# A change to a kernel

A Trainium2 kernel in raw Bass for eight cores. Each change is traced through the code before it is run; then its result is given, and at the end why.

## The inputs

From the reference program:

~~~python
D_MODEL = 1024
BATCH = 2
SEQ = 8192
DEPTH = 2
N_MEM = 256
D_A = D_MODEL // 2
D_B = D_MODEL // 2
A_KERNEL = 31
B_KERNEL = 3
D_EVEN_IN = 2 * D_A + 3 * D_B
CHUNK = 128
C_GROUPS = 8
D_C = D_MODEL
C_GROUP_DIM = D_C // C_GROUPS
XA_HEADS = 4
XA_HEAD_DIM = D_MODEL // XA_HEADS
D_FF = ((8 * D_MODEL // 3 + 255) // 256) * 256
N_EVEN = (DEPTH + 1) // 2
N_ODD = DEPTH // 2
RMS_EPS = 1e-6
LN_EPS = 1e-5
kernel_name = 'hybrid_conv_sgu_memxattn_encoder'
def setup_inputs(seed: int = 0) -> dict:
    key = jax.random.key(seed)
    ks = iter(jax.random.split(key, 40))
    def nrm(shape, scale):
        return jax.random.normal(next(ks), shape, jnp.float32) * scale
    def gain(shape):
        return 1.0 + 0.1 * jax.random.normal(next(ks), shape, jnp.float32)
    D = D_MODEL
    return {
        'x': nrm((BATCH, SEQ, D), 1.0),
        'mem': nrm((BATCH, N_MEM, D), 1.0),
        'g_mix': gain((DEPTH, D)),
        'g_xattn': gain((DEPTH, D)),
        'g_mem': gain((DEPTH, D)),
        'g_ffn': gain((DEPTH, D)),
        'g_final': gain((D,)),
        'ev_w_in': nrm((N_EVEN, D, D_EVEN_IN), D ** -0.5),
        'ev_a_conv_w': nrm((N_EVEN, A_KERNEL, D_A), A_KERNEL ** -0.5),
        'ev_a_conv_b': nrm((N_EVEN, D_A), 0.02),
        'ev_a_ln_g': gain((N_EVEN, D_A)),
        'ev_a_ln_b': nrm((N_EVEN, D_A), 0.02),
        'ev_b_conv_w': nrm((N_EVEN, B_KERNEL, D_B), B_KERNEL ** -0.5),
        'ev_b_conv_b': nrm((N_EVEN, D_B), 0.02),
        'ev_w_out': nrm((N_EVEN, D_A + D_B, D), (D_A + D_B) ** -0.5),
        'od_w_in': nrm((N_ODD, D, 2 * D_C), D ** -0.5),
        'od_c_ln_g': gain((N_ODD, D_C)),
        'od_c_ln_b': nrm((N_ODD, D_C), 0.02),
        'od_w_s': nrm((N_ODD, C_GROUPS, CHUNK, CHUNK), CHUNK ** -0.5),
        'od_b_s': gain((N_ODD, C_GROUPS, CHUNK)),
        'od_w_out': nrm((N_ODD, D_C, D), D_C ** -0.5),
        'xa_w_q': nrm((DEPTH, D, D), D ** -0.5),
        'xa_w_k': nrm((DEPTH, D, D), D ** -0.5),
        'xa_w_v': nrm((DEPTH, D, D), D ** -0.5),
        'xa_w_o': nrm((DEPTH, D, D), D ** -0.5),
        'ffn_w_gate': nrm((DEPTH, D, D_FF), D ** -0.5),
        'ffn_w_up': nrm((DEPTH, D, D_FF), D ** -0.5),
        'ffn_w_down': nrm((DEPTH, D_FF, D), D_FF ** -0.5),
    }
~~~

## The kernel

This version passes the check below. Parts that the changes do not touch are left out, as marked.

~~~python
import numpy as np
import concourse.bass as bass
import concourse.mybir as mybir
from concourse.bass_utils import run_bass_kernel_spmd
F32 = mybir.dt.float32
BF16 = mybir.dt.bfloat16
AF = mybir.ActivationFunctionType
ALU = mybir.AluOpType
NCORES = 8
D = 1024
KC = 8
SEQ = 8192
TCORE = 2048
TH = 1024
NHALF = 2
TT = 512
NTT = TH // TT
HALO = 16
XROWS = TH + 2 * HALO
# ... lines 20 to 27 stand in the diff
SB_LIMIT = 229376
V_GMIX, V_GXA, V_GMEM, V_GFFN, V_GFIN = 0, 16, 32, 48, 64
V_CAB, V_LAG, V_LAB, V_CBW, V_CBB, V_LCG, V_LCB, NV = 72, 104, 136, 168, 180, 184, 192, 200
NPH = 8
CPB = 128 // NPH
NG = 512 // CPB
# ... lines 34 to 45 stand in the diff
    def __init__(self, items):
        self.items = items
        self.i = 0
    def next(self):
        it = self.items[self.i % len(self.items)]
        self.i += 1
        return it
class Prog:
    ENGS = ("pe", "act", "dve", "pool", "sp")
    def __init__(self):
        self.streams = {e: [] for e in self.ENGS}
        self.dma_cnt = {}
        self.final_dma = set()
# ... lines 59 to 64 stand in the diff
                deps[id(s.w)] = s.w
        for s in writes:
            if s.w is not None:
                deps[id(s.w)] = s.w
            for r in s.r.values():
                deps[id(r)] = r
        for s in reads:
            s.r[eng if dma is None else ("dma", id(o))] = o
        for s in writes:
            s.w = o
            s.r = {}
        deps.pop(id(o), None)
        o.deps = []
        for d in deps.values():
            if d.dma is None and dma is None and d.eng == "pe" and eng == "pe":
                continue
            o.deps.append(d)
            if d.dma is None:
                d.need_inc = True
        if dma is not None:
            self.dma_cnt[dma] = self.dma_cnt.get(dma, 0) + 16
            o.dma_val = self.dma_cnt[dma]
        self.streams[eng].append(o)
        return o
# ... lines 89 to 99 left out
    def emit(self, nc, block, esem, dsem):
        def make(name):
            ops = self.streams[name]
            def body(e):
                waited = {}
                for o in ops:
                    need = {}
                    for d in o.deps:
                        if d.dma is not None:
                            key, val, h = ("d", d.dma), d.dma_val, dsem[d.dma]
                        else:
                            key, val, h = ("e", d.eng, d.idx[0]), d.idx[1], esem[(d.eng, d.idx[0])]
                        if need.get(key, (0, None))[0] < val:
                            need[key] = (val, h)
                    for key, (val, h) in need.items():
                        if key[0] == "e":
                            later = [k for k in waited if k[0] == "e" and k[1] == key[1] and k[2] > key[2]]
                            if later:
                                continue
                        if waited.get(key, 0) < val:
                            e.wait_ge(h, val)
                            waited[key] = val
                    ins = o.fn(e)
                    if o.dma is not None:
                        ins.then_inc(dsem[o.dma], 16)
# ... lines 125 to 135 left out
class Buf:
    __slots__ = ("t", "slot", "dma")
    def __init__(self, t, slot, dma=None):
        self.t = t
        self.slot = slot
        self.dma = dma
class Builder:
    def __init__(self):
        self.nc = bass.Bass("TRN2", target_bir_lowering=False)
        self.P = Prog()
        self.off = SB_BASE
        self.bank_i = 0
        self.ws_i = 0
# ... lines 149 to 152 left out
        self.diag_done = False
# ... lines 154 to 156 left out
    def sb(self, name, shape, dtype):
        sz = 4 if dtype == F32 else 2
        n = 1
        for s in shape[1:]:
            n *= s
        off = (self.off + 31) // 32 * 32
        t = self.nc.alloc_sbuf_tensor_at(name, list(shape), dtype, offset=off)
        self.off = off + n * sz
        assert self.off <= SB_LIMIT, (name, self.off)
        return t
    def _declare_dram(self):
        nc = self.nc
        def din(name, shape):
            return nc.dram_tensor(name, list(shape), F32, kind="ExternalInput").ap()
        self.x_in = din("x_in", [NHALF, D, XROWS])
        self.mem = din("mem", [D, NMEM])
        self.vecs = din("vecs", [128, NV])
# ... lines 174 to 179 stand in the diff
        self.ev_w_out = din("ev_w_out", [D, D])
        self.od_w_in = din("od_w_in", [D, 2048])
        self.od_w_out = din("od_w_out", [D, D])
        self.xa_w = {n: din("xa_w_" + n, [2, D, D]) for n in "qkvo"}
        self.ffn_w_gate = din("ffn_w_gate", [2, D, DFF])
        self.ffn_w_up = din("ffn_w_up", [2, D, DFF])
        self.ffn_w_down = din("ffn_w_down", [2, DFF, D])
        self.out = nc.dram_tensor("out", [D, TCORE], F32, kind="ExternalOutput").ap()
# ... lines 188 to 195 stand in the diff
        self.hTh_s = [S(f"hTh{k}") for k in range(KC)]
        self.nTh = self.sb("nTh", [128, KC, 2 * HALO], BF16)
        self.nTh_s = [S(f"nTh{k}") for k in range(KC)]
# ... lines 199 to 204 left out
        self.wt = self.sb("wt", [128, NG * NSH * NPH], BF16)
        self.wt_s = S("wt")
        self.mask = self.sb("mask", [128, CPB], BF16)
        self.mask32 = self.sb("mask32", [128, CPB], F32)
        self.mask_s = S("mask")
# ... lines 210 to 221 stand in the diff
        self.t32 = Ring([Buf(self.sb(f"t32_{i}", [128, TT], F32), S(f"t32_{i}")) for i in range(4)])
        self.memnT = self.sb("memnT", [128, 2, KC, NMEM], BF16)
        self.memnT_s = [S("memnT0"), S("memnT1")]
        self.sgb = self.sb("sgb", [128, 8, 128], F32)
        self.sgb_s = S("sgb")
        self.small = self.sb("small", [128, 16], F32)
        self.small_s = S("small")
# ... lines 229 to 264 stand in the diff
        self.y_s = [[S(f"y{k}_{t}") for t in range(NTT)] for k in range(KC)]
        self.v_ln = self.sb("v_ln", [128, 8, D], BF16)
        self.v_ln_s = [S(f"v_ln{c}") for c in range(8)]
        u_end = max(u_end, self.off)
        self.off = u0
        self.vg4 = self.sb("vg4", [128, 4, D], F32)
        self.vg4_s = [S(f"vg4_{c}") for c in range(4)]
        self.off = u0
        self.qT = self.sb("qT", [128, KC, TH], BF16)
        self.qT_s = [[S(f"qT{k}_{t}") for t in range(NTT)] for k in range(KC)]
        self.oT = self.sb("oT", [128, KC, TH], BF16)
        self.oT_s = [[S(f"oT{k}_{t}") for t in range(NTT)] for k in range(KC)]
        self.pT = Ring([Buf(self.sb(f"pT{i}", [128, 2, TT], BF16), S(f"pT{i}")) for i in range(2)])
        self.kT = self.sb("kT", [128, KC, NMEM], BF16)
        self.kT_s = [S(f"kT{m}") for m in range(KC)]
        self.vv = self.sb("vv", [128, 2, D], BF16)
        self.vv_s = [S(f"vv{m}") for m in range(2)]
        u_end = max(u_end, self.off)
        self.off = u0
        self.hid = self.sb("hid", [128, FC, TH], BF16)
        self.hid_s = [[S(f"hid{f}_{t}") for t in range(NTT)] for f in range(FC)]
        u_end = max(u_end, self.off)
        self.off = u_end
        self.union_slot = S("union")
        self.ps = [nc.alloc_psum_tensor(f"ps{i}", [128, TT], F32) for i in range(8)]
        self.ps_s = [S(f"ps{i}") for i in range(8)]
    def bank(self):
        for _ in range(16):
            b = self.bank_i % 8
            self.bank_i += 1
            if b in self.reserved:
                continue
            sl = self.ps_s[b]
            if sl.w is not None and not sl.r:
                continue
            return b
        raise RuntimeError("no free PSUM bank")
    def push(self, key, fn, lag=2):
        self.dq.append((fn, key, self.tickc + lag))
# ... lines 304 to 309 left out
    def want(self, key):
        while any(e[1] == key for e in self.dq):
            self.dq.pop(0)[0]()
# ... lines 313 to 321 left out
    def norm_job(self, key, src_k, src_s, n, gcol, dst_k, dst_s):
        P = self.P
        st = {"b": None, "cnt": 0, "r": None}
        def sq(k):
            if st["b"] is None:
                st["b"] = self.bank()
                self.reserved.add(st["b"])
            b = st["b"]
            ps = self.ps[b]
            first, last = st["cnt"] == 0, st["cnt"] == KC - 1
            st["cnt"] += 1
            q = self.sqr.next()
            P.add("act", lambda e: e.activation(out=q.t[:, 0:n], in_=src_k(k), func=AF.Square),
                  reads=[src_s[k]], writes=[q.slot])
            P.add("pe", lambda e: e.matmul(ps[:, 0:n], lhsT=self.ones[:, :], rhs=q.t[:, 0:n], start=first, stop=last),
                  reads=[q.slot, self.ones_s], writes=[self.ps_s[b]])
# ... lines 338 to 350 left out
        j.key, j.sq, j.rstd, j.scale, j.st = key, sq, rstd, scale, st
# ... lines 352 to 356 left out
    def push_finish(self, j, lag):
        self.push(j.key, j.rstd, lag)
        for k in range(0, KC, 2):
            self.push(j.key, lambda k=k: (j.scale(k), j.scale(k + 1)), lag)
    def main_job(self, h, tt, gcol):
        hb, hs = self.htile(h, tt)
        sl = slice(tt * TT, (tt + 1) * TT)
        return self.norm_job(("n", tt), lambda k: hb[:, k, :], hs, TT,
                             gcol, lambda k: self.nT[:, k, sl], [self.nT_s[k][tt] for k in range(KC)])
    def final_job(self, h, tt):
# ... lines 367 to 373 stand in the diff
        hb, hs = self.htile(h, tt)
        c0 = h * TH + tt * TT
        def piece(k):
            j.scale(k)
            j.scale(k + 1)
            self.P.add("sp", lambda e: e.dma_start(
                out=self.out[k * 128:(k + 2) * 128, c0:c0 + TT].rearrange("(k p) c -> p k c", p=128),
                in_=hb[:, k:k + 2, :]), reads=[hs[k], hs[k + 1]], dma=f"os{k // 2}_{h}{tt}")
            self.P.final_dma.add(f"os{k // 2}_{h}{tt}")
        for k in range(0, KC, 2):
            self.push(j.key, lambda k=k: piece(k), 1)
    def union_switch(self, new_slots):
        pass
    def mm_group(self, b, pairs, n, reads, split=None):
        ps = self.ps[b]
        out = ps[:, 0:n] if split is None else ps[:, 0:n].rearrange("p (a b) -> p a b", a=split)
        np_ = len(pairs)
        def fn(e):
            ins = None
            for i, (l, r) in enumerate(pairs):
                ins = e.matmul(out, lhsT=l, rhs=r, start=(i == 0), stop=(i == np_ - 1))
            return ins
        o = self.P.add("pe", fn, reads=reads, writes=[self.ps_s[b]])
# ... lines 397 to 410 stand in the diff
        if extra_sub is not None:
            self.P.add("dve", lambda e: e.tensor_scalar(out=t.t[:, 0:n], in0=ps[:, 0:n], scalar1=scale, scalar2=eps,
                                                        op0=ALU.mult, op1=ALU.add),
                       reads=[self.ps_s[b]], writes=[t.slot])
# ... lines 415 to 435 left out
    def linear(self, slab, slab_s, mloc, kc, rhs_k, rhs_s, n, split=None):
        b = self.bank()
        pairs = [(slab[:, k, mloc * 128:(mloc + 1) * 128], rhs_k(k)) for k in range(kc)]
        self.mm_group(b, pairs, n, reads=[slab_s] + list(rhs_s), split=split)
        return b
    def tok(self, t):
        return lambda k, tt: t[:, k, tt * TT:(tt + 1) * TT]
    def residual_add(self, b, m, tt, phased=False):
        hb, hs = self.htile(self.h, tt)
        h, ps = hb[:, m, :], self.ps[b][:, :]
        if phased:
            h = h.rearrange("p (m q) -> p m q", q=NPH)
# ... lines 448 to 473 stand in the diff
            block(sl1[0], sl1[1], 1, 512, 1)
        else:
            for s_ in range(D // 128):
# ... lines 477 to 484 stand in the diff
        P.add("sp", lambda e: e.dma_start(out=self.vec[:, :], in_=self.vecs), writes=[self.vec_s], dma="vec")
        P.add("pool", lambda e: e.memset(self.ident[:, :], 0.0), writes=[self.ident_s])
# ... lines 487 to 504 left out
        P = self.P
# ... lines 506 to 510 left out
    def setup_ws(self, half):
        P = self.P
        if half == 0:
            P.add("pool", lambda e: e.dma_start(out=self.w_sT[:, :, :], in_=self.od_w_s), writes=[self.w_sT_s],
                  dma="w_s")
        b2 = self.bank()
        ps2 = self.ps[b2]
        P.add("pe", lambda e: e.matmul(ps2[:, :], lhsT=self.ones[:, :], rhs=self.w_sT[:, half * 4:(half + 1) * 4, :],
                                       start=True, stop=True),
              reads=[self.w_sT_s, self.ones_s], writes=[self.ps_s[b2]])
        for gl in range(4):
            g = half * 4 + gl
            P.add("dve", lambda e, g=g, gl=gl: e.scalar_tensor_tensor(
# ... lines 524 to 538 stand in the diff
            P.add("pool", lambda e, j=j: e.tensor_tensor(
                out=self.diagB[:, j, :, :],
# ... lines 541 to 543 left out
    def setup_mem(self):
        ms = [self.mst_s] * KC
        jobs = [self.norm_job("setup", lambda k: self.mst[:, k, :], ms, NMEM, V_GMEM + l * 8,
# ... lines 547 to 551 left out
        for k in range(KC):
            self.push("setup", lambda k=k: (j0.scale(k), j1.scale_with(j0, k)), 6)
    def x_dma(self, h, tt):
        hb, hs = self.htile(h, tt)
        for k in range(0, KC, 2):
            self.P.add("sp", lambda e, k=k: e.dma_start(
# ... lines 558 to 569 stand in the diff
    def load_halo(self):
        jh = self.norm_job("halo", lambda k: self.hTh[:, k, :], self.hTh_s, 2 * HALO, V_GMIX,
                           lambda k: self.nTh[:, k, :], self.nTh_s)
        for k in range(KC):
            self.push("halo", lambda k=k: jh.sq(k), 1)
        self.push_finish(jh, 1)
    def l0_mixer(self):
        P = self.P
        W = self.ev_w_in
        tiles = [(tt, TT) for tt in range(NTT)] + [(-1, 2 * HALO)]
        def rhs_of(tt):
            if tt >= 0:
                self.want(("n", tt))
                sl = slice(tt * TT, (tt + 1) * TT)
                return (lambda k: self.nT[:, k, sl]), [self.nT_s[k][tt] for k in range(KC)]
            self.want("halo")
# ... lines 586 to 601 stand in the diff
        for tt, n in tiles:
            self.tick_n = 3 if tt == 0 else 2
            for j in range(4):
                rk, rs = rhs_of(tt)
                bv = self.linear(svs[j // 2][0], svs[j // 2][1], j % 2, KC, rk, rs, n)
                bg = self.linear(sgs[j // 2][0], sgs[j // 2][1], j % 2, KC, rk, rs, n)
# ... lines 608 to 616 left out
                for m0, w, i0 in pieces:
                    P.add("dve", lambda e, t=t, bv=bv, j=j, m0=m0, w=w, i0=i0: e.tensor_tensor(
                        out=self.a_ext[:, j, :, m0:m0 + w],
                        in0=self.ps[bv][:, i0:i0 + w * NPH].rearrange("p (m q) -> p q m", q=NPH),
                        in1=t.t[:, i0:i0 + w * NPH].rearrange("p (m q) -> p q m", q=NPH), op=ALU.mult),
                        reads=[self.ps_s[bv], t.slot], writes=[self.a_ext_s[j]])
# ... lines 623 to 637 stand in the diff
                bc = self.linear(sc, sc_s, j, KC, rk, rs, n)
                t = self.t32.next()
                P.add("act", lambda e, t=t, bh=bh, n=n: e.activation(out=t.t[:, 0:n], in_=self.ps[bh][:, 0:n],
                                                                     func=AF.Copy),
                      reads=[self.ps_s[bh]], writes=[t.slot])
                pieces = [(1 + tt * TT, 0, TT)] if tt >= 0 else [(0, HALO - 1, 1), (1 + TH, HALO, 1)]
                for o0, i0, w in pieces:
                    P.add("dve", lambda e, t=t, bc=bc, o0=o0, i0=i0, w=w: e.tensor_tensor(
                        out=self.b_ext[:, j, o0:o0 + w], in0=self.ps[bc][:, i0:i0 + w],
                        in1=t.t[:, i0:i0 + w], op=ALU.mult),
                        reads=[self.ps_s[bc], t.slot], writes=[self.b_ext_s[j]])
        def conv(j):
            for x in range(2):
# ... lines 651 to 668 stand in the diff
                    op=ALU.add), reads=[self.ps_s[b], self.vec_s], writes=[self.ac_s[q]])
                src = self.ac[:, 4 * q:4 * q + 4, :].rearrange("p a b -> p (a b)")
                for i, (ring, f) in enumerate(((self.acb, AF.Copy), (self.sqa, AF.Square))):
                    u = ring.next()
                    P.add("act", lambda e, u=u, f=f, src=src: e.activation(out=u.t[:, :], in_=src, func=f),
                          reads=[self.ac_s[q]], writes=[u.slot])
# ... lines 675 to 690 left out
        mr, rstd = self.rsr.next(), self.rsr.next()
# ... lines 692 to 696 left out
        P.add("dve", lambda e: e.tensor_tensor(out=t2.t[:, 0:ML], in0=mr.t[:, 0:ML], in1=mr.t[:, 0:ML],
                                               op=ALU.mult), reads=[mr.slot], writes=[t2.slot])
        P.add("dve", lambda e: e.scalar_tensor_tensor(out=t1.t[:, 0:ML], in0=t1.t[:, 0:ML], scalar=LN_EPS,
                                                      in1=t2.t[:, 0:ML], op0=ALU.add, op1=ALU.subtract),
              reads=[t1.slot, t2.slot], writes=[t1.slot])
        P.add("act", lambda e: e.activation(out=t2.t[:, 0:ML], in_=t1.t[:, 0:ML], func=AF.Ln),
# ... lines 703 to 714 stand in the diff
                P.add("act", lambda e, g=g: e.activation(
                    out=self.yP[:, g, :], in_=self.ac[:, g, :], func=AF.Silu,
                    scale=self.vec[:, V_LAG + g:V_LAG + g + 1], bias=self.vec[:, V_LAB + g:V_LAB + g + 1]),
                    reads=[self.ac_s[q], self.vec_s], writes=[self.yP_s[q // 2]])
# ... lines 719 to 723 left out
        for tt in range(NTT):
            for j in range(4):
                bcv = self.bank()
                pairs = [(self.diagB[:, j, k, :], self.b_ext[:, j, tt * TT + k:tt * TT + k + TT]) for k in range(3)]
# ... lines 728 to 731 left out
                P.add("act", lambda e, t=t, bcv=bcv, j=j: e.activation(
                    out=t.t[:, :], in_=self.ps[bcv][:, :], func=AF.Identity,
                    bias=self.vec[:, V_CBB + j:V_CBB + j + 1]),
                    reads=[self.ps_s[bcv], self.vec_s], writes=[t.slot])
                P.add("dve", lambda e, t=t, bgb=bgb, j=j, tt=tt: e.tensor_tensor(
                    out=self.ph(self.yB, j, tt), in0=self.ps[bgb][:, :].rearrange("p (m q) -> p q m", q=NPH),
                    in1=t.t[:, :].rearrange("p (m q) -> p q m", q=NPH), op=ALU.mult),
# ... lines 739 to 746 stand in the diff
    def shuffle_in(self, j):
        P = self.P
        for p in range(NPH):
            P.add("sp", lambda e, p=p: e.dma_start(out=self.aD[j][:, p, :, :], in_=self.a_ext[:, j, p, :]),
                  reads=[self.a_ext_s[j]], writes=[self.aD_s[j][p]], dma=f"aw{j}")
        P.add("sp", lambda e: e.dma_start(out=self.aP[:, j * 8:(j + 1) * 8, :],
# ... lines 753 to 755 left out
        P = self.P
# ... lines 757 to 762 left out
    def l1_mixer(self):
        P = self.P
        W = self.od_w_in
# ... lines 766 to 770 left out
        for tt in range(NTT):
            self.want(("n", tt))
            for cc in range(4):
                c = tt * 4 + cc
                for fh in range(2):
                    b = self.bank()
                    slab, ss = sv[fh]
                    pairs = [(self.nT[:, k, c * 128:(c + 1) * 128], slab[:, k, :]) for k in range(KC)]
# ... lines 779 to 782 left out
                st = self.t32.next()
# ... lines 784 to 802 left out
        for tt in range(NTT):
            sl = slice(tt * TT, (tt + 1) * TT)
            for g in range(8):
                slab, ss = su[g // 4]
                bs = self.bank()
                ps = self.ps[bs]
                def fn(e, ps=ps, tt=tt, g=g):
                    ins = None
                    for cc in range(4):
                        c = tt * 4 + cc
                        ins = e.matmul(ps[:, cc * 128:(cc + 1) * 128], lhsT=self.v_ln[:, c, g * 128:(g + 1) * 128],
                                       rhs=self.w_sT[:, g, :], start=True, stop=True)
                    return ins
# ... lines 816 to 824 left out
                P.add("dve", lambda e, t1=t1, ps=ps, g=g: e.scalar_tensor_tensor(
# ... lines 826 to 828 left out
                    in1=self.sgb[:, g, :].unsqueeze(1).to_broadcast([128, 4, 128]),
                    op0=ALU.mult, op1=ALU.add), reads=[self.ps_s[bs], self.sgb_s, self.vec_s], writes=[t1.slot])
# ... lines 831 to 858 stand in the diff
            for tt in range(NTT):
                self.want(("n", tt))
                sl = slice(tt * TT, (tt + 1) * TT)
                for ml in range(4):
                    m = s * 4 + ml
                    b = self.linear(slab, ss, ml, KC, lambda k, sl=sl: self.nT[:, k, sl],
# ... lines 865 to 871 left out
        def stage_a(i):
# ... lines 873 to 875 left out
            for mc in range(2):
                b = self.bank()
                pairs = [(self.kT[:, 2 * hh + hc, mc * 128:(mc + 1) * 128], self.qT[:, 2 * hh + hc, sl])
# ... lines 879 to 884 left out
        def stage_b(i):
# ... lines 886 to 897 left out
            for oc in range(2):
                b = self.bank()
                f0 = (2 * hh + oc) * 128
                pairs = [(self.vv[:, mc, f0:f0 + 128], pT.t[:, mc, :]) for mc in range(2)]
                self.mm_group(b, pairs, TT, reads=[self.vv_s[0], self.vv_s[1], pT.slot])
                P.add("dve", lambda e, b=b, oc=oc: e.tensor_tensor(
                    out=self.oT[:, 2 * hh + oc, sl], in0=self.ps[b][:, :], in1=rs.t[:, :], op=ALU.mult),
                    reads=[self.ps_s[b], rs.slot], writes=[self.oT_s[2 * hh + oc][tt]])
        stage_a(0)
        for i in range(len(its)):
# ... lines 908 to 914 stand in the diff
        for s in range(6):
            cw = min(512, DFF - s * 512)
            sg, sg_s = self.ld(wg, s * 512, cw, KC)
            su, su_s = self.ld(wu, s * 512, cw, KC)
            for tt in range(NTT):
                self.want(("n", tt))
                sl = slice(tt * TT, (tt + 1) * TT)
                for fl in range(cw // 128):
# ... lines 923 to 925 left out
                    bg = self.linear(sg, sg_s, fl, KC, rk, rs, TT)
                    bu = self.linear(su, su_s, fl, KC, rk, rs, TT)
                    t = self.t32.next()
                    P.add("act", lambda e, t=t, bg=bg: e.activation(out=t.t[:, :], in_=self.ps[bg][:, :], func=AF.Silu),
                          reads=[self.ps_s[bg]], writes=[t.slot])
# ... lines 931 to 943 stand in the diff
        for s in old_slots:
            if s.w is not None:
                ws.append(s.w)
# ... lines 947 to 954 stand in the diff
        out = []
        for g in groups:
            if isinstance(g, Slot):
                out.append(g)
            else:
                for x in g:
                    out.extend(self.flat(x))
        return out
    def build(self):
        nc = self.nc
        S_l0 = self.flat(self.a_ext_s, self.b_ext_s, self.yA_s, self.yB_s, self.ac_s, self.aP_s, self.yP_s, self.wm_s,
                         [b.slot for b in self.acb.items], [b.slot for b in self.sqa.items])
# ... lines 967 to 980 stand in the diff
        self.setup_mem()
# ... lines 982 to 1005 stand in the diff
        dma_names = sorted(self.P.dma_cnt.keys())
        from contextlib import ExitStack
        with ExitStack() as st:
            neps = self.P.assign()
            esem = {(e, i): st.enter_context(nc.semaphore(f"s_{e}{i}")) for e in Prog.ENGS for i in range(neps[e])}
            dsem = {n: st.enter_context(nc.semaphore("d_" + n)) for n in dma_names}
# ... lines 1012 to 1022 left out
def _host_inputs(inp):
# ... lines 1024 to 1037 left out
    phased = lambda v: np.tile(np.asarray(v, np.float32).reshape(NG, CPB).T, (NPH, 1))
# ... lines 1039 to 1084 left out
~~~

## The check

Each version is built for the chip and then run in the instruction-level simulator with its race detector on. The run must end, and the outputs must be finite and agree with the reference within bounds. A version can fail by a data race, a semaphore race, a deadlock, NaN or inf, wrong values, a read of memory that it has not written, or a refusal by the build. The simulator fills memory that was never written with NaN and refuses most reads of bytes that still belong to an earlier tile. The race detector takes semaphore waits and drains, with what follows from them, as order. Queue order serves between TensorE's matmuls and transposes, except in the row-tile case below; on another engine it does not order a compute instruction's write after an earlier compute instruction's read, whatever the distance. It also counts as data races, when nothing orders them, two engines on one PSUM bank and 32-partition quadrant, reads included; two matmuls from different row tiles of one tiling mode into one bank and quadrant; and two Pool instructions in which different Q7 cores both read or both write the same 16 partitions, the cores being counted from each operand's start partition. A wait on an engine's compute instruction covers its earlier compute instructions. Most reads of SBUF or PSUM bytes last written under another tensor's name are refused, padding included.

## Change 1, to the kernel above

~~~diff
--- before.py
+++ after.py
@@ -20,8 +20,8 @@
 DFF = 2816
 FC = DFF // 128
 NMEM = 256
-NS = 4
-WSLOT = 4096
+NS = 8
+WSLOT = 2048
 RMS_EPS = 1e-6
 LN_EPS = 1e-5
 SB_BASE = 16512
@@ -34,12 +34,17 @@
 ML = TH // NPH
 ME = ML + 4
 NSH = 5
+NWM = 4
 class Slot:
     __slots__ = ("name", "w", "r")
     def __init__(self, name):
         self.name = name
         self.w = None
         self.r = {}
+def _flat(x):
+    if isinstance(x, Slot):
+        return [x]
+    return [s for y in x for s in _flat(y)]
 class Op:
     __slots__ = ("eng", "fn", "deps", "idx", "need_inc", "dma", "dma_val")
 class Ring:
@@ -59,6 +64,7 @@
     def add(self, eng, fn, reads=(), writes=(), dma=None):
         o = Op()
         o.eng, o.fn, o.dma, o.need_inc, o.idx, o.dma_val = eng, fn, dma, False, None, None
+        reads, writes = _flat(reads), _flat(writes)
         deps = {}
         for s in reads:
             if s.w is not None:
@@ -174,6 +180,7 @@
         self.lnc = din("lnc", [3, D])
         self.convw = din("convw", [128, NG * NSH * NPH])
         self.aD = nc.dram_tensor("aD", [4, 8, NPH, CPB, ME], BF16, kind="Internal").ap()
+        self.wmD = nc.dram_tensor("wmD", [8, 128, 4 * NSH * 128], BF16, kind="Internal").ap()
         self.yD = nc.dram_tensor("yD", [4, 8, NPH, CPB, ML], BF16, kind="Internal").ap()
         self.od_w_s = din("od_w_s", [128, 8, 128])
         self.ev_w_in = din("ev_w_in", [D, 2560])
@@ -188,8 +195,8 @@
     def _alloc(self):
         nc = self.nc
         S = Slot
-        self.hb = [self.sb(f"hT{i}", [128, KC, TT], F32) for i in range(3)]
-        self.hb_s = [[S(f"hT{i}_{k}") for k in range(KC)] for i in range(3)]
+        self.hb = [self.sb(f"hT{i}", [128, KC, TT], F32) for i in range(4)]
+        self.hb_s = [[S(f"hT{i}_{k}") for k in range(KC)] for i in range(4)]
         self.nT = self.sb("nT", [128, KC, TH], BF16)
         self.nT_s = [[S(f"nT{k}_{t}") for t in range(NTT)] for k in range(KC)]
         self.hTh = self.sb("hTh", [128, KC, 2 * HALO], F32)
@@ -210,12 +217,13 @@
         self.Eph = self.sb("Eph", [128, 128], BF16)
         self.Eph_s = S("Eph")
         self.aD_s = [[S(f"aD{j}_{p}") for p in range(NPH)] for j in range(4)]
+        self.wmD_s = [S(f"wmD{i}") for i in range(8)]
         self.yD_s = [S(f"yD{j}") for j in range(4)]
         self.diagB = self.sb("diagB", [128, 4, 3, 128], BF16)
         self.diagB_s = S("diagB")
         self.w_sT = self.sb("w_sT", [128, 8, 128], BF16)
         self.w_sT_s = S("w_sT")
-        self.wbuf = [self.sb(f"wbuf{i}", [128, WSLOT], BF16) for i in range(NS)]
+        self.wbuf = self.sb("wbuf", [128, NS * WSLOT], BF16)
         self.wbuf_s = [S(f"wbuf{i}") for i in range(NS)]
         self.sqr = Ring([Buf(self.sb(f"sq{i}", [128, TT], BF16), S(f"sq{i}")) for i in range(4)])
         self.rsr = Ring([Buf(self.sb(f"rs{i}", [128, TT], F32), S(f"rs{i}")) for i in range(2)])
@@ -229,36 +237,40 @@
         self.epsc = self.sb("epsc", [128, 2], F32)
         self.epsc_s = S("epsc")
         u0 = self.off
-        self.mst = self.sb("mst", [128, KC, NMEM], F32)
-        self.mst_s = S("mst")
-        self.off = u0
         self.yA = self.sb("yA", [128, 4, TH], BF16)
         self.yAp_s = [[S(f"yA{k}_{p}") for p in range(NPH)] for k in range(4)]
         self.yA_s = [[ps, ps] for ps in self.yAp_s]
         self.off = u0
         self.ac = self.sb("ac", [128, NG, ML], F32)
         self.ac_s = [S(f"ac{q}") for q in range(8)]
-        self.yB = self.sb("yB", [128, 4, TH], BF16)
-        self.yB_s = [[S(f"yB{k}_{t}") for t in range(NTT)] for k in range(4)]
-        a0 = self.off
+        a1 = self.off
+        self.off = a1 - 4 * NPH * ME * 2
         self.a_ext = self.sb("a_ext", [128, 4, NPH, ME], BF16)
         self.a_ext_s = [S(f"a_ext{j}") for j in range(4)]
-        a1 = self.off
-        self.off = a0
-        self.b_ext = self.sb("b_ext", [128, 4, XROWS], BF16)
-        self.b_ext_s = [S(f"b_ext{j}") for j in range(4)]
-        self.off = a1
+        assert self.off == a1
         self.aP = self.sb("aP", [128, NG, ME], BF16)
         self.aP_s = [S(f"aP{j}") for j in range(4)]
         a2 = self.off
         self.off = a1
+        self.yB = self.sb("yB", [128, 4, TH], BF16)
+        self.yB_s = [[S(f"yB{k}_{t}") for t in range(NTT)] for k in range(4)]
+        self.off = a2
+        self.mst = self.sb("mst", [128, KC, NMEM], F32)
+        self.mst_s = S("mst")
+        self.off = a2
+        self.b_ext = self.sb("b_ext", [128, 4, XROWS], BF16)
+        self.b_ext_s = [S(f"b_ext{j}") for j in range(4)]
+        self.acb = Ring([Buf(self.sb(f"acb{i}", [128, TT], BF16), S(f"acb{i}")) for i in range(2)])
+        self.sqa = Ring([Buf(self.sb(f"sqa{i}", [128, TT], BF16), S(f"sqa{i}")) for i in range(2)])
+        w0 = self.off
+        self.wm = [self.sb(f"wm{i}", [128, 4, NSH, 128], BF16) for i in range(NWM)]
+        self.wm_s = [S(f"wm{i}") for i in range(NWM)]
+        a3 = self.off
+        self.off = w0 + 2 * 4 * NSH * 128 * 2
         self.yP = self.sb("yP", [128, NG, ML], BF16)
         self.yP_s = [S(f"yP{j}") for j in range(4)]
-        self.off = a2
-        self.acb = Ring([Buf(self.sb(f"acb{i}", [128, TT], BF16), S(f"acb{i}")) for i in range(4)])
-        self.sqa = Ring([Buf(self.sb(f"sqa{i}", [128, TT], BF16), S(f"sqa{i}")) for i in range(4)])
-        self.wm = [self.sb(f"wm{i}", [128, 8, NSH, 128], BF16) for i in range(2)]
-        self.wm_s = [[S(f"wm{i}_{x}") for x in range(2)] for i in range(2)]
+        assert self.off <= a3
+        self.off = a3
         u_end = self.off
         self.off = u0
         self.y = self.sb("y", [128, KC, TH], BF16)
@@ -367,7 +379,7 @@
         hb, hs = self.htile(h, tt)
         return self.norm_job(("f", tt), lambda k: hb[:, k, :], hs, TT, V_GFIN, lambda k: hb[:, k, :], hs)
     def htile(self, h, tt):
-        i = (2 * h + tt) % 3
+        i = 2 * h + tt
         return self.hb[i], self.hb_s[i]
     def push_final(self, j, h, tt):
         self.push(j.key, j.rstd, 1)
@@ -397,14 +409,17 @@
         self.tick()
         return o
     def ld(self, w2d, c0, cw, kc, after=()):
+        n = 1 if kc * cw <= WSLOT else 2
+        if self.ws_i % n:
+            self.ws_i += 1
         i = self.ws_i % NS
-        self.ws_i += 1
-        assert kc * cw <= WSLOT
-        view = self.wbuf[i][:, 0:kc * cw].rearrange("p (k c) -> p k c", c=cw)
+        self.ws_i += n
+        assert kc * cw <= n * WSLOT
+        view = self.wbuf[:, i * WSLOT:i * WSLOT + kc * cw].rearrange("p (k c) -> p k c", c=cw)
         src = w2d[:, c0:c0 + cw].rearrange("(k p) c -> p k c", p=128)
-        self.P.add("pool", lambda e: e.dma_start(out=view, in_=src), reads=list(after), writes=[self.wbuf_s[i]],
-                   dma=f"w{i}")
-        return view, self.wbuf_s[i]
+        slots = self.wbuf_s[i:i + n]
+        self.P.add("pool", lambda e: e.dma_start(out=view, in_=src), reads=after, writes=slots, dma=f"w{i}")
+        return view, slots
     def rstd_bc(self, b, n, scale, eps, extra_sub=None):
         ps = self.ps[b]
         t = self.t32.next()
@@ -448,26 +463,22 @@
             ps = ps.rearrange("p (q m) -> p m q", q=NPH)
         self.P.add("dve", lambda e: e.tensor_tensor(out=h, in0=h, in1=ps, op=ALU.add),
                    reads=[self.ps_s[b], hs[m]], writes=[hs[m]])
-    def proj_residual(self, w2d, src, src_s, kc, nxt=None, final=False, phased=False):
-        lag = 2 if kc == KC else 1
+    def proj_residual(self, w2d, src, src_s, kc, final=False, phased=False, slabs=None):
         h = self.h
-        jobs = [self.final_job(h, tt) if final else self.main_job(h, tt, nxt) for tt in range(NTT)]
+        jobs = [self.final_job(h, tt) for tt in range(NTT)] if final else None
         def block(slab, ss, s_, cw, tt):
             for ml in range(cw // 128):
                 m = s_ * (cw // 128) + ml
                 b = self.linear(slab, ss, ml, kc, lambda k: src(k, tt),
                                 self.flat([src_s[k][tt] for k in range(kc)]), TT, split=NPH if phased else None)
                 self.residual_add(b, m, tt, phased)
-                j = jobs[tt]
-                self.push(j.key, lambda j=j, m=m: j.sq(m), lag)
-                if m == KC - 1:
-                    if final:
+                if final:
+                    j = jobs[tt]
+                    self.push(j.key, lambda j=j, m=m: j.sq(m), 1)
+                    if m == KC - 1:
                         self.push_final(j, h, tt)
-                    else:
-                        self.push_finish(j, lag)
         if kc == KC:
-            sl0 = self.ld(w2d, 0, 512, kc)
-            sl1 = self.ld(w2d, 512, 512, kc)
+            sl0, sl1 = slabs or [self.ld(w2d, i * 512, 512, kc) for i in range(2)]
             block(sl0[0], sl0[1], 0, 512, 0)
             block(sl1[0], sl1[1], 1, 512, 0)
             block(sl0[0], sl0[1], 0, 512, 1)
@@ -477,8 +488,6 @@
                 slab, ss = self.ld(w2d, s_ * 128, 128, kc)
                 for tt in range(NTT):
                     block(slab, ss, s_, 128, tt)
-                    if not final and s_ == KC - 1 and tt == 0:
-                        self.want(jobs[0].key)
     def setup(self):
         P = self.P
         nc = self.nc
@@ -524,15 +533,22 @@
                 out=self.sgb[:, g, :], in0=ps2[:, gl * 128:(gl + 1) * 128],
                 scalar=self.vec[:, V_LCB + g:V_LCB + g + 1], in1=self.sgb[:, g, :], op0=ALU.mult, op1=ALU.add),
                 reads=[self.ps_s[b2], self.vec_s, self.sgb_s], writes=[self.sgb_s])
-    def build_wm(self, j, x, after=()):
-        i = j % 2
-        for gl in range(x * 4, x * 4 + 4):
-            c0 = (j * 8 + gl) * NSH * NPH
+    def build_wm(self, i):
+        w = self.wm[i % NWM]
+        for gl in range(4):
+            c0 = (i * 4 + gl) * NSH * NPH
             self.P.add("pool", lambda e, gl=gl, c0=c0: e.tensor_tensor(
-                out=self.wm[i][:, gl, :, :].rearrange("p d (q c) -> p (d q) c", c=CPB),
+                out=w[:, gl, :, :].rearrange("p d (q c) -> p (d q) c", c=CPB),
                 in0=self.mask[:, :].unsqueeze(1).to_broadcast([128, NSH * NPH, CPB]),
                 in1=self.wt[:, c0:c0 + NSH * NPH].unsqueeze(2).to_broadcast([128, NSH * NPH, CPB]), op=ALU.mult),
-                reads=[self.mask_s, self.wt_s] + list(after), writes=[self.wm_s[i][x]])
+                reads=[self.mask_s, self.wt_s], writes=[self.wm_s[i % NWM]])
+    def spill_wm(self, i):
+        self.P.add("sp", lambda e: e.dma_start(out=self.wmD[i], in_=self.wm[i % NWM][:, :, :, :].rearrange(
+            "p g d c -> p (g d c)")), reads=[self.wm_s[i % NWM]], writes=[self.wmD_s[i]], dma=f"ws{i}")
+    def load_wm(self, i):
+        self.P.add("sp", lambda e: e.dma_start(out=self.wm[i % NWM][:, :, :, :].rearrange(
+            "p g d c -> p (g d c)"), in_=self.wmD[i]), reads=[self.wmD_s[i]], writes=[self.wm_s[i % NWM]],
+            dma=f"wl{i}")
     def setup_diag(self):
         P = self.P
         for j in range(4):
@@ -558,12 +574,25 @@
                 out=hb[:, k:k + 2, :],
                 in_=self.x_in[h, k * 128:(k + 2) * 128, tt * TT:(tt + 1) * TT].rearrange("(k p) c -> p k c", p=128)),
                 writes=[hs[k], hs[k + 1]], dma=f"x{k // 2}_{h}{tt}")
+    GCOL = {"l0": V_GMIX, "xa0": V_GXA, "ff0": V_GFFN, "l1": V_GMIX + 8, "xa1": V_GXA + 8, "ff1": V_GFFN + 8}
+    ORDER = ["l0", "xa0", "ff0", "l1", "xa1", "ff1"]
+    def next_norms(self):
+        if self.h == 0:
+            name, h = self.phase, 1
+        elif self.phase == "ff1":
+            return
+        else:
+            name, h = self.ORDER[self.ORDER.index(self.phase) + 1], 0
+        for tt in range(NTT):
+            self.load_x(h, tt, self.GCOL[name])
+        if name == "l0":
+            self.load_halo()
     def halo_dma(self, h):
         self.P.add("sp", lambda e: e.dma_start(
             out=self.hTh[:, :, :], in_=self.x_in[h, :, TH:XROWS].rearrange("(k p) c -> p k c", p=128)),
             writes=self.hTh_s, dma="xh")
-    def load_x(self, h, tt):
-        j = self.main_job(h, tt, V_GMIX)
+    def load_x(self, h, tt, gcol=V_GMIX):
+        j = self.main_job(h, tt, gcol)
         for k in range(KC):
             self.push(j.key, lambda k=k: j.sq(k), 1)
         self.push_finish(j, 1)
@@ -586,16 +615,26 @@
             return (lambda k: self.nTh[:, k, :]), self.nTh_s
         sva = self.ld(W, 0, 256, KC)
         sga = self.ld(W, 512, 256, KC)
-        first = not self.diag_done
+        self.phase_fence(self.ac_s + self.flat(self.yA_s), self.a_ext_s)
+        self.phase_fence(self.flat(self.yB_s), self.aP_s)
+        self.phase_fence(self.yP_s, self.wm_s[2:4])
+        first = self.h == 0
         if first:
-            self.diag_done = True
             P.add("pool", lambda e: e.dma_start(out=self.wt[:, :], in_=self.convw), writes=[self.wt_s], dma="wt")
-        self.build_wm(0, 0)
-        self.build_wm(0, 1)
-        svb = self.ld(W, 256, 256, KC, after=[sva[1]] if first else ())
-        sgb_ = self.ld(W, 768, 256, KC, after=[sga[1]] if first else ())
-        self.build_wm(1, 0)
-        self.build_wm(1, 1)
+            self.build_wm(0)
+            self.build_wm(1)
+        svb = self.ld(W, 256, 256, KC)
+        sgb_ = self.ld(W, 768, 256, KC)
+        if first:
+            self.build_wm(2)
+            self.build_wm(3)
+        sh, sh_s = self.ld(W, 1024, 512, KC)
+        sc, sc_s = self.ld(W, 2048, 512, KC)
+        for i in range(NWM):
+            if first:
+                self.spill_wm(i)
+            else:
+                self.load_wm(i)
         if first:
             self.setup_diag()
         svs, sgs = (sva, svb), (sga, sgb_)
@@ -623,15 +662,18 @@
                 if tt < 0:
                     self.shuffle_in(j)
         self.flush(keep="setup")
-        self.phase_fence([self.mst_s], self.ac_s)
-        sh, sh_s = self.ld(W, 1024, 512, KC)
-        sc, sc_s = self.ld(W, 2048, 512, KC)
+        self.want("setup")
+        self.phase_fence([self.mst_s], self.b_ext_s)
+        self.phase_fence(self.a_ext_s + self.flat(self.yA_s), self.ac_s)
+        if first:
+            self.x_dma(1, 0)
+            self.halo_dma(1)
+            self.x_dma(1, 1)
         sb_, sb_s = self.ld(W, 1536, 512, KC)
         self.tick_n = 2
         lnb = [self.bank() for _ in range(2)]
         self.reserved.update(lnb)
         def bproj(j):
-            self.phase_fence([self.a_ext_s[j]], [self.b_ext_s[j]])
             for tt, n in tiles:
                 rk, rs = rhs_of(tt)
                 bh = self.linear(sh, sh_s, j, KC, rk, rs, n)
@@ -651,18 +693,22 @@
                 q = 2 * j + x
                 b = self.bank()
                 ps = self.ps[b]
-                def fn(e, ps=ps, x=x):
+                def fn(e, ps=ps, x=x, q=q):
                     ins = None
                     for gl in range(4):
                         for d in range(NSH):
                             ins = e.matmul(ps[:, gl * ML:(gl + 1) * ML],
-                                           lhsT=self.wm[j % 2][:, x * 4 + gl, d, :],
+                                           lhsT=self.wm[q % NWM][:, gl, d, :],
                                            rhs=self.aP[:, j * 8 + x * 4 + gl, d:d + ML],
                                            start=(d == 0), stop=(d == NSH - 1))
                     return ins
-                P.add("pe", fn, reads=[self.aP_s[j], self.wm_s[j % 2][x]], writes=[self.ps_s[b]])
-                if j < 2:
-                    self.build_wm(j + 2, x)
+                P.add("pe", fn, reads=[self.aP_s[j], self.wm_s[q % NWM]], writes=[self.ps_s[b]])
+                if q + NWM < 8:
+                    if first:
+                        self.build_wm(q + NWM)
+                        self.spill_wm(q + NWM)
+                    else:
+                        self.load_wm(q + NWM)
                 P.add("dve", lambda e, ps=ps, q=q: e.tensor_tensor(
                     out=self.ac[:, 4 * q:4 * q + 4, :], in0=ps[:, :].rearrange("p (a b) -> p a b", b=ML),
                     in1=self.vec[:, V_CAB + 4 * q:V_CAB + 4 * q + 4].unsqueeze(2).to_broadcast([128, 4, ML]),
@@ -703,12 +749,14 @@
               reads=[t1.slot], writes=[t2.slot])
         P.add("act", lambda e: e.activation(out=rstd.t[:, 0:ML], in_=t2.t[:, 0:ML], func=AF.Exp, scale=-0.5),
               reads=[t2.slot], writes=[rstd.slot])
-        self.phase_fence(self.aP_s, self.yP_s)
+        self.phase_fence(self.wm_s[2:4], self.yP_s)
         self.phase_fence(self.ac_s, self.flat(self.yA_s))
+        self.phase_fence(self.aP_s, self.flat(self.yB_s))
+        wo = [self.ld(self.ev_w_out, i * 512, 512, KC) for i in range(2)]
         def norm(q):
             a = self.ac[:, 4 * q:4 * q + 4, :]
             for st, op in ((mr, ALU.subtract), (rstd, ALU.mult)):
-                P.add("dve", lambda e, st=st, op=op: e.tensor_tensor(
+                P.add("pool" if st is mr else "dve", lambda e, st=st, op=op: e.tensor_tensor(
                     out=a, in0=a, in1=st.t[:, 0:ML].unsqueeze(1).to_broadcast([128, 4, ML]), op=op),
                     reads=[self.ac_s[q], st.slot], writes=[self.ac_s[q]])
             for g in range(4 * q, 4 * q + 4):
@@ -739,8 +787,9 @@
                     reads=[self.ps_s[bgb], t.slot], writes=[self.yB_s[j][tt]])
         self.want("norm")
         self.tick_n = 2
+        self.next_norms()
         self.proj_residual(self.ev_w_out, lambda k, tt: self.ph(self.yA if k < 4 else self.yB, k % 4, tt),
-                           self.yA_s + self.yB_s, KC, nxt=V_GXA, phased=True)
+                           self.yA_s + self.yB_s, KC, phased=True, slabs=wo)
     def ph(self, t, j, tt):
         w = TT // NPH
         return t[:, j, :].rearrange("p (q m) -> p q m", q=NPH)[:, :, tt * w:(tt + 1) * w]
@@ -831,28 +880,30 @@
                 P.add("dve", lambda e, t1=t1, ug=ug, g=g, sl=sl: e.tensor_tensor(
                     out=self.y[:, g, sl], in0=t1.t[:, :], in1=ug.t[:, :], op=ALU.mult),
                     reads=[t1.slot, ug.slot], writes=[self.y_s[g][tt]])
-        self.proj_residual(self.od_w_out, self.tok(self.y), self.y_s, KC, nxt=V_GXA + 8)
+        self.next_norms()
+        self.proj_residual(self.od_w_out, self.tok(self.y), self.y_s, KC)
     def xattn(self, l):
         P = self.P
         sm = self.small
         wk, wv = self.xa_w["k"][l], self.xa_w["v"][l]
-        for s in range(2):
-            slab, ss = self.ld(wk, s * 512, 512, KC)
-            for ml in range(4):
-                m = s * 4 + ml
-                b = self.linear(slab, ss, ml, KC, lambda k: self.memnT[:, l, k, :], [self.memnT_s[l]], NMEM)
-                P.add("act", lambda e, b=b, m=m: e.activation(out=self.kT[:, m, :], in_=self.ps[b][:, 0:NMEM],
-                                                              func=AF.Copy),
-                      reads=[self.ps_s[b]], writes=[self.kT_s[m]])
-        for s in range(2):
-            slab, ss = self.ld(wv, s * 512, 512, KC)
-            for mc in range(2):
-                b = self.bank()
-                pairs = [(self.memnT[:, l, k, mc * 128:(mc + 1) * 128], slab[:, k, :]) for k in range(KC)]
-                self.mm_group(b, pairs, TT, reads=[ss, self.memnT_s[l]])
-                P.add("act", lambda e, b=b, mc=mc, s=s: e.activation(out=self.vv[:, mc, s * 512:(s + 1) * 512],
-                                                                     in_=self.ps[b][:, :], func=AF.Copy),
-                      reads=[self.ps_s[b]], writes=[self.vv_s[mc]])
+        if self.h == 0:
+            for s in range(2):
+                slab, ss = self.ld(wk, s * 512, 512, KC)
+                for ml in range(4):
+                    m = s * 4 + ml
+                    b = self.linear(slab, ss, ml, KC, lambda k: self.memnT[:, l, k, :], [self.memnT_s[l]], NMEM)
+                    P.add("act", lambda e, b=b, m=m: e.activation(out=self.kT[:, m, :], in_=self.ps[b][:, 0:NMEM],
+                                                                  func=AF.Copy),
+                          reads=[self.ps_s[b]], writes=[self.kT_s[m]])
+            for s in range(2):
+                slab, ss = self.ld(wv, s * 512, 512, KC)
+                for mc in range(2):
+                    b = self.bank()
+                    pairs = [(self.memnT[:, l, k, mc * 128:(mc + 1) * 128], slab[:, k, :]) for k in range(KC)]
+                    self.mm_group(b, pairs, TT, reads=[ss, self.memnT_s[l]])
+                    P.add("act", lambda e, b=b, mc=mc, s=s: e.activation(out=self.vv[:, mc, s * 512:(s + 1) * 512],
+                                                                         in_=self.ps[b][:, :], func=AF.Copy),
+                          reads=[self.ps_s[b]], writes=[self.vv_s[mc]])
         wq = self.xa_w["q"][l]
         for s in range(2):
             slab, ss = self.ld(wq, s * 512, 512, KC)
@@ -908,7 +959,8 @@
             if i + 1 < len(its):
                 stage_a(i + 1)
             stage_b(i)
-        self.proj_residual(self.xa_w["o"][l], self.tok(self.oT), self.oT_s, KC, nxt=V_GFFN + l * 8)
+        self.next_norms()
+        self.proj_residual(self.xa_w["o"][l], self.tok(self.oT), self.oT_s, KC)
     def ffn(self, l):
         P = self.P
         wg, wu, wd = self.ffn_w_gate[l], self.ffn_w_up[l], self.ffn_w_down[l]
@@ -931,13 +983,8 @@
                     P.add("dve", lambda e, t=t, bu=bu, f=f, sl=sl: e.tensor_tensor(
                         out=self.hid[:, f, sl], in0=self.ps[bu][:, :], in1=t.t[:, :], op=ALU.mult),
                         reads=[self.ps_s[bu], t.slot], writes=[self.hid_s[f][tt]])
-        if l == 0:
-            self.proj_residual(wd, self.tok(self.hid), self.hid_s, FC, nxt=V_GMIX + 8)
-            return
-        if self.h + 1 < NHALF:
-            self.load_x(self.h + 1, 0)
-            self.load_halo()
-        self.proj_residual(wd, self.tok(self.hid), self.hid_s, FC, final=True)
+        self.next_norms()
+        self.proj_residual(wd, self.tok(self.hid), self.hid_s, FC, final=(l == 1 and self.h == 1))
     def phase_fence(self, old_slots, new_slots):
         ws = []
         rs = {}
@@ -947,8 +994,8 @@
             for k, r in s.r.items():
                 rs[(k, id(r))] = r
         for n in new_slots:
-            for i, w in enumerate(ws):
-                n.r[("fw", i)] = w
+            for w in ws:
+                n.r[("fw", id(w))] = w
             for k, r in rs.items():
                 n.r[("fr",) + k] = r
     def flat(self, *groups):
@@ -967,14 +1014,12 @@
         S_l1 = self.flat(self.v_ln_s, self.vg4_s, self.y_s)
         S_xa = self.flat(self.qT_s, self.oT_s, [b.slot for b in self.pT.items], self.kT_s, self.vv_s)
         S_ff = self.flat(self.hid_s)
-        phases = [("l0", S_l0), ("xa0", S_xa), ("ff0", S_ff), ("l1", S_l1), ("xa1", S_xa), ("ff1", S_ff)]
+        slots = {"l0": S_l0, "xa0": S_xa, "ff0": S_ff, "l1": S_l1, "xa1": S_xa, "ff1": S_ff}
         self.setup()
         self.x_dma(0, 0)
         self.halo_dma(0)
         self.x_dma(0, 1)
         self.setup_dma()
-        self.x_dma(1, 0)
-        self.h = 0
         self.load_x(0, 0)
         self.load_x(0, 1)
         self.load_halo()
@@ -982,24 +1027,25 @@
         for i in range(2):
             self.push("setup", lambda i=i: self.setup_ws(i), 6)
         prev = S_l0
-        for h in range(NHALF):
-            self.h = h
-            for name, slots in phases:
-                if slots is not prev:
-                    self.phase_fence(prev, slots)
-                prev = slots
+        for name in self.ORDER:
+            if name != "l0":
+                self.phase_fence(prev, slots[name])
+            prev = slots[name]
+            for h in range(NHALF):
+                self.phase, self.h = name, h
                 if name == "l0":
-                    if h > 0:
-                        self.push(("n", 1), lambda h=h: self.x_dma(h, 1), 1)
-                        self.load_x(h, 1)
                     self.l0_mixer()
                 elif name == "l1":
                     self.l1_mixer()
                 elif name.startswith("xa"):
                     self.xattn(int(name[2]))
                 else:
-                    if name == "ff1" and h + 1 < NHALF:
-                        self.halo_dma(h + 1)
+                    if name == "ff1" and h == 1:
+                        for tt in range(NTT):
+                            j = self.final_job(0, tt)
+                            for k in range(KC):
+                                self.push(j.key, lambda j=j, k=k: j.sq(k), 0)
+                            self.push_final(j, 0, tt)
                     self.ffn(int(name[2]))
         self.flush()
         assert not self.reserved, self.reserved
~~~

### Trace

1. Hunks in order.
   - Constants: NS 4 to 8, WSLOT 4096 to 2048; NWM = 4; `_flat` added and used in `Prog.add`.
   - DRAM `wmD` [8,128,2560] bf16, with slots `wmD_s`.
   - `hT` has four tiles. `wbuf` is one tensor. The union is laid out anew: `a_ext` sits in the tail of `ac`, `yB` on `aP`, `mst` and `b_ext` at a2, `acb`/`sqa` shrink from 4 to 2, `wm` is four small tiles, `yP` lies on wm2 and wm3.
   - `htile` is 2h+tt. `ld` takes one or two slots.
   - `proj_residual` loses its norm jobs; `next_norms` pushes them beforehand.
   - `build_wm(i)`, `spill_wm`, `load_wm`.
   - l0: new fences, early weight loads, x of half 1 loaded there, one subtraction moved to Pool, `wo` preloaded.
   - l1, xattn and ffn call `next_norms`; kT and vv are built only at h == 0.
   - `phase_fence` keys by id. The build loop is phase-outer, half-inner, with final jobs for half 0 pushed before ff1 of half 1.

2. Space. 16512 + 65536 (hT) = 82048; nT 98432; hTh, nTh 99968. Lines 199 to 204 are left out; vec (800), ones (256) and ident (512) are used elsewhere, giving 101536 if they are all. wt 104096, masks 104192, Eph 104448, diagB 107520, w_sT 109568, wbuf 142336, sqr 146432, rsr 150528, t32 158720, memnT 166912, sgb 171008, small 171072, epsc 171080, aligned to 171104. ac ends at a1 = 187488. a_ext is 4·8·132·2 = 8448 bytes from 179040, a multiple of 32, so `assert self.off == a1` holds. aP ends at a2 = 195936; yB at 195680; mst at 204128; b_ext at 204384; acb and sqa at 208480; four wm of 5120 at 228960. That leaves 416 bytes below `SB_LIMIT`. yP is w0+10240+8192, below w0+20480. xattn and ffn need 45056 each, l1 32768. It fits, with a thin margin over the left-out lines.

3. `ld`. Does slot pairing alias? cw 256 with kc 8 is 2048, one slot; 512 is 4096, two; FC·128 = 2816, two; the last ffn slab of 256 takes one. `if self.ws_i % n` aligns pairs to even slots, so i+1 is at most 7. First l0: sva 0, sga 1, svb 2, sgb 3, sh 4-5, sc 6-7, sb_ 0-1, wo 2-3 and 4-5. sb_ survives the B loop. wo's second slab replaces sh, so every `bproj` must be recorded by then; its calls are in lines 675 to 690 or thereabouts, left out. The second l0 starts at 14: 6, 7, 0, 1, 2-3, 4-5, sb_ 6-7, wo 0-1 and 2-3, the same relation. Semaphores: a pair increments w_even only. A later single load at an odd slot depends on that pair and its PE readers, and the pair depended on the earlier odd load's readers. No two loads on one semaphore are in flight together. Closed by `writes=slots`.

4. `_flat` accepts `[slab_s] + list(rhs_s)`, where slab_s is now a list. It recurses to Slots, so all visible calls work.

5. Weight masks. Block q = 2j+x uses `wm[q % NWM][:, gl, d, :]`, and `c0 = (i * 4 + gl) * NSH * NPH` gives group 4q+gl, equal to `j * 8 + x * 4 + gl`. q=0 builds 4 into wm0 after the matmul is recorded; q=3 builds 7; q=4 builds none. The spill DMA is kept in `wm_s.r`, so the rebuild waits for it. In half 1 `load_wm(i)` reads `wmD_s[i]`, whose writer is the ws{i} DMA. Each ws and wl semaphore is used once. Both sides are 2560 bf16 per partition.

6. Overlays inside l0. a_ext is read by the aw DMAs; `phase_fence(self.a_ext_s + self.flat(self.yA_s), self.ac_s)` makes ac wait for the largest aw value. yA covers ac bytes 0 to 8192 and a_ext starts at 7936, so they share 256 bytes. In half 1 `phase_fence(self.ac_s + self.flat(self.yA_s), self.a_ext_s)` covers both. aP and yB are fenced both ways, wm2/wm3 and yP likewise. The lead fences run once per half, before the writes.

7. mst and b_ext. Is a setup job still reading mst when b_ext is written? `self.want("setup")` records them all first, then the fence `[self.mst_s]` to b_ext_s follows. mst ends 256 bytes before b_ext does and never reaches acb.

8. l1 in two successive halves: vg4 and y both start at u0, and no fence stands between half 0's y and half 1's vg4 in printed lines. y of half 0 is read by `proj_residual` matmuls. Any writer of vg4 in half 1 takes v matmul output, so it waits for a PE instruction issued after those projections. The check says a wait on an engine's compute instruction covers its earlier compute instructions, and the Trainium skill's TensorE page has MATMULs complete in program order. No race follows. The vg4 to y order within a half lies in left-out lines and is unchanged.

9. xattn and ffn across halves. kT and vv are kept: half 1 writes only qT, oT and pT, which lie elsewhere and keep their own slots. hid has no overlay.

10. Norm order. At h == 0 `next_norms` names the same phase and tiles 2, 3, which hold the previous phase's result. At h == 1 it names the next phase for tiles 0, 1, already projected. All nT reads of the running half come before the call. For l0, tiles 2, 3 and hTh arrive from `x_dma(1, ...)` and `halo_dma(1)`, recorded after the flush, with the old halo already used up by `self.want("halo")`. The nTh reads in `bproj` precede the new halo job.

11. Rings. rsr has two buffers; mr and rstd are held over pushed `norm` pieces. The queue was emptied by flush and want, and `self.want("norm")` precedes `next_norms`, so no rstd steals them. In xattn `want(("n", tt))` drains the jobs before stage_b takes its buffer. The q slab loop wants both tt.

12. acb and sqa with two items: each conv half-block takes one of each. The statistics matmuls reading them are in lines 675 to 690, left out. Recorded within the same `conv(j)`, two items suffice; deferred past two blocks they would read replaced values. The printed lines do not show this.

13. Pool subtraction: `"pool" if st is mr else "dve"` has ac and mr in SBUF, fp32, no PSUM operand. The DVE multiply waits through `ac_s[q]`. All Pool operands start at partition 0, so each core keeps its own partitions.

14. Final jobs. For half 0 they are pushed before ffn of half 1 and follow any remaining n jobs in the queue. Its hb tiles are not written afterwards except by their own scale, and `os` names differ by h. Half 1's jobs hold two reserved banks of eight, and each queue is first in, first out. `self.h = 0` is gone, but printed setup uses no `self.h`; the loop sets it. Every dependency points back in recording order, so no cycle arises.

15. Weighing. No certain fault was found. Residual risks are the statistics ring (step 12), the position of `bproj` (step 3) and the 416 bytes (step 2). The riskiest new access is a_ext of half 1 over ac and yA of half 0, closed by `phase_fence(self.ac_s + self.flat(self.yA_s), self.a_ext_s)`. The forecast is a pass.

Verdict before the run: it passes the check (chance of passing: 82 in 100).

### Result

The version passed the check. It also gave the right result on a Trainium2 chip.

## Why change 1 passed

A near version failed with a data race:

~~~text
RaceCondition: Single-core race (core 0)
WRITE(a_ext_77) without proper synchronization with prior op WRITE(mst_74) that updates d_mst to 16, but this WRITE only waited on d_mst >= 0. The prior op is SDMA packets on HWDGE queue of SP (qSPDynamicHW) engines 0,1,2,3,4,5,6,7,8,9,10,11,12,13,14,15 (#10 on engine 0).
Prior Instruction I-15223 :  SP DMACopy out=[dt.float32@mst_74_set:[[2048, 128], [256, 8], [1, 256]]] in=[dt.float32@mem_set:[[256, 128], [32768, 8], [1, 256]]] queue=qSPDynamicHW mode=Copy oob_is_err=True cce_op=AluOpType.bypass single_packet=False ant_dge_precooked=True  update:S[d_mst]+=16
[cut]
~~~

From that version to this one:

~~~diff
--- before.py
+++ after.py
@@ -238,7 +238,4 @@
         self.epsc_s = S("epsc")
         u0 = self.off
-        self.mst = self.sb("mst", [128, KC, NMEM], F32)
-        self.mst_s = S("mst")
-        self.off = u0
         self.yA = self.sb("yA", [128, 4, TH], BF16)
         self.yAp_s = [[S(f"yA{k}_{p}") for p in range(NPH)] for k in range(4)]
@@ -258,4 +255,7 @@
         self.yB = self.sb("yB", [128, 4, TH], BF16)
         self.yB_s = [[S(f"yB{k}_{t}") for t in range(NTT)] for k in range(4)]
+        self.off = a2
+        self.mst = self.sb("mst", [128, KC, NMEM], F32)
+        self.mst_s = S("mst")
         self.off = a2
         self.b_ext = self.sb("b_ext", [128, 4, XROWS], BF16)
@@ -663,5 +663,7 @@
                     self.shuffle_in(j)
         self.flush(keep="setup")
-        self.phase_fence([self.mst_s] + self.a_ext_s + self.flat(self.yA_s), self.ac_s)
+        self.want("setup")
+        self.phase_fence([self.mst_s], self.b_ext_s)
+        self.phase_fence(self.a_ext_s + self.flat(self.yA_s), self.ac_s)
         if first:
             self.x_dma(1, 0)
~~~

The easiest place to break was `mst` among the overlaid l0 tensors. `a_ext` now ends where `ac` ends, so it begins 7936 bytes after `u0`. In the near version `mst` began at `u0` with 8·256·4 = 8192 bytes per partition, so its last 256 bytes lay under the start of `a_ext`. Its only fence, `[self.mst_s] + self.a_ext_s + ... , self.ac_s`, protected `ac`. It came after the `a_ext` writes and never entered `a_ext_s`. The message names that pair: `WRITE(a_ext_77)` against the DMA `WRITE(mst_74)`, with only `d_mst >= 0` waited for.

In the passing version `self.off = a2` puts `mst` above `ac`, `a_ext`, `aP` and `yB`. Of the l0 tensors it then shares bytes with `b_ext` alone. `self.want("setup")` records the remaining setup readers, and `self.phase_fence([self.mst_s], self.b_ext_s)` hands them to the first `b_ext` writer. In the kernel before the change, `a_ext` came after the whole of `ac` and `yB`, out of reach of `mst`.

The deciding rule comes from the code: `Prog.add` orders by slot, not by address, so two names on the same bytes need a fence, disjoint offsets or, as in step 8, an order that follows from other recorded waits. The DMA page agrees that landed data is known by the full completion count.

The trace in hindsight. The forecast was right. Step 7 decided it, with step 2 placing `mst` from 195936 to 204128, clear of `a_ext`, which ends at 187488. Step 6 found the 7936-byte start of `a_ext` but tested it only against `yA`; the old place of `mst` was not considered, and step 15 ranked the `a_ext` over `ac` and `yA` overlay as riskiest. The doubts about the two-item `acb`/`sqa` rings in step 12, the `bproj` calls in step 3, and the 416 bytes in step 2 rested on left-out lines; the passing run settles them for the checker, and the right result on the chip agrees.

To carry over. When a tensor in a hand-laid union moves, compute its byte range against every other name that is live or pending there, early setup staging included, and where bytes are shared check that a fence into the slots of the one written later, or an order that follows from other recorded waits, comes before its first write and after the last recorded use of the old bytes.
